# A change to a kernel

A Trainium2 kernel in raw Bass. Each change is traced through the code before it is run; then its result is given, and at the end why.

## The inputs

From the reference program:

~~~python
D_MODEL = 1024
BATCH = 1
SEQ = 512
DEPTH = 1
DEC_BATCH = 8
DEC_SEQ = 1
PAST_LEN = 4096
PAGE_SIZE = 128
N_META = 16
POOL_WIDTH = D_MODEL // 2
POOL_WINDOWS = (2, 4, 8, 16)
N_POOL_GROUPS = len(POOL_WINDOWS)
POOL_GROUP = POOL_WIDTH // N_POOL_GROUPS
POOL_STATE = max(POOL_WINDOWS) - 1
HEAD_DIM = 64
N_HEADS = (D_MODEL // 2) // HEAD_DIM
N_KV_HEADS = 2
GQA_GROUP = N_HEADS // N_KV_HEADS
ATTN_WIDTH = N_HEADS * HEAD_DIM
KV_WIDTH = N_KV_HEADS * HEAD_DIM
MIX_WIDTH = POOL_WIDTH + ATTN_WIDTH
IN_WIDTH = POOL_WIDTH + ATTN_WIDTH + 2 * KV_WIDTH
WINDOW = 128
BLOCK = 128
ROPE_DIM = HEAD_DIM // 4
ROPE_THETA = 500000.0
D_FF = ((8 * D_MODEL // 3 + 127) // 128) * 128
EPS = 1e-6
SCALE = HEAD_DIM ** -0.5
NEG_INF = -1e30
kernel_name = 'hymba_pool_swa_sink_macaron_step'
_drawn_inputs = setup_inputs
def setup_inputs(seed: int = 0) -> dict:
    key = jax.random.key(seed)
    ks = jax.random.split(key, 24)
    nrm = lambda k, shape, scale: scale * jax.random.normal(k, shape, jnp.float32)
    gain = lambda k, shape: 1.0 + 0.05 * jax.random.normal(k, shape, jnp.float32)
    n_win = min(WINDOW, PAST_LEN)
    return {
        'x_prompt': nrm(ks[0], (BATCH, SEQ, D_MODEL), 1.0),
        'x_sample': nrm(ks[1], (DEC_BATCH, DEC_SEQ, D_MODEL), 1.0),
        'state_pool': nrm(ks[2], (DEPTH, DEC_BATCH, POOL_STATE, POOL_WIDTH), 1.0),
        'cache_k': nrm(ks[3], (DEPTH, DEC_BATCH, n_win, N_KV_HEADS, HEAD_DIM), 1.0),
        'cache_v': nrm(ks[4], (DEPTH, DEC_BATCH, n_win, N_KV_HEADS, HEAD_DIM), 1.0),
        'meta_tokens': nrm(ks[5], (N_META, D_MODEL), 1.0),
        'ffn1_norm': gain(ks[6], (DEPTH, D_MODEL)),
        'ffn1_w_gate': nrm(ks[7], (DEPTH, D_MODEL, D_FF), D_MODEL ** -0.5),
        'ffn1_w_up': nrm(ks[8], (DEPTH, D_MODEL, D_FF), D_MODEL ** -0.5),
        'ffn1_w_down': nrm(ks[9], (DEPTH, D_FF, D_MODEL), D_FF ** -0.5),
        'mix_norm': gain(ks[10], (DEPTH, D_MODEL)),
        'w_in': nrm(ks[11], (DEPTH, D_MODEL, IN_WIDTH), D_MODEL ** -0.5),
        'q_norm': gain(ks[12], (DEPTH, HEAD_DIM)),
        'k_norm': gain(ks[13], (DEPTH, HEAD_DIM)),
        'attn_sinks': nrm(ks[14], (DEPTH, N_HEADS), 1.0),
        'pool_w': nrm(ks[15], (DEPTH, N_POOL_GROUPS, POOL_GROUP, POOL_GROUP), POOL_GROUP ** -0.5),
        'pool_scale': gain(ks[16], (DEPTH, POOL_WIDTH)),
        'w_out': nrm(ks[17], (DEPTH, MIX_WIDTH, D_MODEL), MIX_WIDTH ** -0.5),
        'ffn2_norm': gain(ks[18], (DEPTH, D_MODEL)),
        'ffn2_w_gate': nrm(ks[19], (DEPTH, D_MODEL, D_FF), D_MODEL ** -0.5),
        'ffn2_w_up': nrm(ks[20], (DEPTH, D_MODEL, D_FF), D_MODEL ** -0.5),
        'ffn2_w_down': nrm(ks[21], (DEPTH, D_FF, D_MODEL), D_FF ** -0.5),
    }
def setup_inputs(seed=0):
    import zlib
    import numpy as np
    out = dict(_drawn_inputs(seed))
    spreads = {}
    factors = {'q_norm': 8.0, 'attn_sinks': 8.0, 'ffn2_norm': 3.401}
    for name, (base, spread) in spreads.items():
        noise = np.random.default_rng([zlib.crc32(name.encode()), seed]).standard_normal(out[name].shape)
        drawn = base * np.exp(spread * noise) if base else spread * noise
        out[name] = __import__('jax').numpy.asarray(drawn.astype(out[name].dtype))
    for name, factor in factors.items():
        out[name] = (out[name] * factor).astype(out[name].dtype)
    return out
~~~

## The kernel

This version passes the check below. Parts that the changes do not touch are left out, as marked.

~~~python
import math
from contextlib import ExitStack
import numpy as np
import concourse.bass as bass
from concourse import mybir
ALU = mybir.AluOpType
ACT = mybir.ActivationFunctionType
F32 = mybir.dt.float32
F32R = mybir.dt.float32r
BF16 = mybir.dt.bfloat16
AX = mybir.AxisListType.X
P = 128
D = 1024
KD = D // P
F = 2816
KF = F // P
META, SEQ, NDEC = 16, 512, 8
TP = META + SEQ
NT = TP + NDEC
NH_ALL = NT // 2
NOUT = SEQ + NDEC
NH_OUT = NOUT // 2
HD = 64
HEADS, KVH = 8, 2
GQ = HEADS // KVH
# ... lines 26 to 37 left out
ROPE = HD // 4
# ... lines 39 to 45 left out
C_DSINK = C_SINK + HEADS
C_IDENT = C_DSINK + 1
# ... lines 48 to 55 stand in the diff
PAIRS = 3
DBLK = PAIRS * P
# ... lines 58 to 68 stand in the diff
PAIR1 = {"v", "q1", "q3"}
NORM_AT = (1, 2, 6)
# ... lines 71 to 83 left out
PLAN = (sequence(0), sequence(1))
def strassen(s, v):
    return 0 <= v < len(PLAN[s]) and PLAN[s][v][0] != "whole"
def part_of(f):
    return max(p for p in range(4) if FIRST[p] <= f)
def unit_no(s, v):
    return sum(strassen(t, w) for t in range(s + 1) for w in range(len(PLAN[t]) if t < s else v))
# ... lines 91 to 93 left out
        for v, unit in enumerate(PLAN[s]):
# ... lines 95 to 105 left out
ALL_PRODUCTS = (max(NUMBER[k] for k in NUMBER if k[0] == 0), len(NUMBER))
def product_no(s, v, name):
# ... lines 108 to 119 stand in the diff
def first_sums(s, v):
    return sum(strassen(t, w) and not sum_by_transfer(t, w)
               for t in range(s + 1) for w in range(len(PLAN[t]) if t < s else v))
def ahead(f):
    return f in [FIRST[p] + i for p in (1, 2, 3) for i in range(AHEAD)]
# ... lines 125 to 140 stand in the diff
    base = (nc.sbuf_base + 31) // 32 * 32
    ARENA = (nc.sbuf_usable_end - base) // 32 * 32 - 32
    ctx.enter_context(nc.sbuf_tensor("arena", [P, ARENA // 4], F32))
    def place(name, shape, dt=F32, offset=None):
        size = int(np.prod(shape[1:])) * (2 if dt == BF16 else 4)
        size = (size + 31) // 32 * 32
        o = at[0] if offset is None else offset
        if offset is None:
            at[0] += size
            assert at[0] <= ARENA, (name, at[0])
        return nc.alloc_sbuf_tensor_at(name, list(shape), dt, offset=base + o), o + size
    xT, _ = place("xT", [P, KD, NT])
    xhi_at = at[0]
    xhi7, _ = place("xhi7", [P, KC, 7 * NH_ALL], F32R)
    xlo_at = at[0]
    xlo7, _ = place("xlo7", [P, KC, 7 * NH_ALL], F32R)
    xfull, _ = place("xfull", [P, KC, 7 * NH_ALL], offset=xlo_at)
# ... lines 158 to 160 left out
    hhi7, _ = place("hhi7", [P, PAIRS, 7 * NH_ALL], F32R)
    hlo_at = at[0]
    hlo7, _ = place("hlo7", [P, PAIRS, 7 * NH_ALL], F32R)
    h_end = at[0]
    hfull7, _ = place("hfull7", [P, PAIRS, 7 * NH_ALL], offset=hlo_at)
    hhi, o = place("hhi", [P, 2 * PAIRS, NT], F32R, offset=h_at)
    assert o <= hlo_at
    hlo, _ = place("hlo", [P, 2 * PAIRS, NT], F32R, offset=hlo_at)
    hfull, hfull_end = place("hfull", [P, 2 * PAIRS, NT], offset=hlo_at)
# ... lines 170 to 172 left out
    wlo7, _ = place("wlo7", [P, 3, 7, BLK], F32R, offset=w_at)
    whi7_at = at[0]
    whi7, _ = place("whi7", [P, 2, 7, BLK], F32R)
# ... lines 176 to 180 left out
    rstd, _ = place("rstd", [P, NT])
    gate, _ = place("gate", [P, NT])
    hid2, _ = place("hid2", [P, 2, NT])
    hid = hid2[:, 0, :]
    upn, _ = place("upn", [P, NT])
    u2c, _ = place("u2c", [P, 2, NH_ALL])
    u4c, _ = place("u4c", [P, NH_ALL])
    fixed, _ = place("fixed", [P, N_FIXED])
    ones, _ = place("ones", [P, 1])
    headsel, _ = place("headsel", [P, 2])
    nrm, _ = place("nrm", [P, 2, 2 * BLKS])
# ... lines 192 to 198 stand in the diff
    small, _ = place("small", [P, 2, 32])
    nsink, _ = place("nsink", [P, HEADS + 1])
    ngain, _ = place("ngain", [P, 3 * KD])
# ... lines 202 to 204 left out
    sqx, o = place("sqx", [P, KD, NT], offset=o)
    o = h_at
    mhi, o = place("mhi", [P, KD, NOUT], F32R, offset=o)
# ... lines 208 to 214 stand in the diff
    assert o <= h_end
    zg, o = place("zg", [P, 2, NT], offset=xhi_end)
    zsq, o = place("zsq", [P, 2, NT], offset=o)
    partner, o = place("partner", [P, 2, NT], offset=o)
# ... lines 219 to 245 left out
    knrm, _ = place("knrm", [P, BLKS, P], offset=o)
# ... lines 247 to 253 left out
    ybuf, o = place("ybuf", [P, KD, NOUT], offset=xhi_at)
    assert o <= xlo_at
    pooled_out = hid2[:, 1, 0:NOUT]
    ps = ctx.enter_context(nc.psum_tensor("ps", [P, 8, 512], F32))
    pair = [ps[:, 0:2, :], ps[:, 2:4, :]]
# ... lines 259 to 280 left out
    unit_done = sem("unit_done")
    evacuated = sem("evacuated")
    consts_made = sem("consts_made")
    masks_loaded = sem("masks_loaded")
    spread = sem("spread")
# ... lines 286 to 298 left out
    silu_ready = sem("silu_ready")
    silu_scaled = sem("silu_scaled")
    hhi_ready = sem("hhi_ready")
    hmoved = sem("hmoved")
    std_made = sem("std_made")
    x_in_std = sem("x_in_std")
    seeded = sem("seeded")
    hsums_made = sem("hsums_made")
    hpair_hi = sem("hpair_hi")
    hpair_lo = sem("hpair_lo")
    dhi_ready = sem("dhi_ready")
    dlo_ready = sem("dlo_ready")
    d_loaded = [sem(f"d_loaded{q}") for q in range(4)]
    hlo_ready = sem("hlo_ready")
# ... lines 313 to 367 left out
    chain_taken = sem("chain_taken")
    up0_taken = sem("up0_taken")
# ... lines 370 to 372 left out
    hid_made = sem("hid_made")
    x_added = sem("x_added")
# ... lines 375 to 390 left out
    before = {}
    for i, u in enumerate(PAIR_USES):
        prev = [v for v in PAIR_USES[:i] if pair_of[v] == pair_of[u]]
        before[u] = E_USE[prev[-1]] + 1 if prev else 0
    filled = {u: i + 1 for i, u in enumerate(extra)}
    summed_at = {0: 4, 1: 7, 2: 9, 3: 10}
    STAGES = [dict(s=0, ua=U_A1, ea=E_A1, c0=0, n=NH_ALL), dict(s=1, ua=U_A2, ea=E_A2, c0=META, n=NH_OUT)]
# ... lines 398 to 405 left out
    def halves(tile2d, n):
        return tile2d.rearrange("p (s n) -> p s n", n=n)
# ... lines 408 to 435 left out
    def sum_step(s, f):
# ... lines 437 to 443 stand in the diff
        if ahead(f):
            return hid2[:, t, c0:c0 + 2 * n]
        return hfull7[:, t // 2, (t % 2) * 2 * n:(t % 2 + 1) * 2 * n] if SPREAD[p] else hfull[:, t, c0:c0 + 2 * n]
    def part_read(engine, s, p):
        if SPREAD[p]:
# ... lines 449 to 454 left out
    def _(sp):
# ... lines 456 to 463 left out
        def load_strassen(s, v):
            unit, r, w = PLAN[s][v], v % 3, width(s, v)
            if unit[0] == "gate":
                src = a[f"gu{s + 1}"][:, unit[1] * 4 * BLK:(unit[1] + 1) * 4 * BLK]
            else:
                at = (FIRST[unit[1]] * KD + unit[2] * 4 * PAIRS) * P
# ... lines 470 to 486 left out
        def load_whole(s, v):
# ... lines 488 to 493 left out
            at = (FIRST[p] * KD + 2 * q * t) * P
# ... lines 495 to 523 left out
        def send_partner(x):
# ... lines 525 to 527 left out
            half = ROPE // 2
# ... lines 529 to 536 left out
        for dst, src in ((ckT[:], a["ck"]), (cv[:], a["cv"]), (stT[:], a["state"])):
# ... lines 538 to 575 left out
    def _(pe):
        def product(c, dst, tiles, x, n, wait_k=None, ks=None, at=None, begin=0, end=None):
# ... lines 578 to 657 left out
        def plain_products_2():
# ... lines 659 to 661 left out
            def plain(j, ks=None, wait_k=None):
                if ks is None or ks[0] == 0:
                    pe.wait_ge(evacuated, E_A2 + j - 1)
# ... lines 665 to 672 left out
        def unit_product(s, v, name):
            n, g = STAGES[s]["n"], PLAN[s][v][0] == "gate"
            block, slot = PROD[name]
            dst = (chain_bank(s, v, n) if name in ("P1", "P6", "P5", "P3") else
# ... lines 677 to 679 left out
            for pr in range(pairs):
# ... lines 681 to 683 left out
                nc.tensor.matmul(dst, whi_t, mhi_t, start=(first and pr == 0), stop=False, skip_group_check=True)
                nc.tensor.matmul(dst, whi_t, mlo_t, start=False, stop=False, skip_group_check=True)
# ... lines 686 to 692 stand in the diff
            if v == 0 and s == 0:
                pe.wait_ge(evacuated, E_A1 + 2 * PLAIN[0] - 1)
            elif v == 1:
                pe.wait_ge(evacuated, STAGES[s]["ea"] + 2 * PLAIN[s])
# ... lines 697 to 704 stand in the diff
        def p7(s, v):
            if v == 0:
                pe.wait_ge(tlo_ready, KC * (s + 1))
            if PLAN[s][v][0] == "spread" and PLAN[s][v][2] == 0:
# ... lines 709 to 715 left out
        def p2(s, v):
            pe.wait_ge(p1_seeded, unit_no(s, v) + 1)
# ... lines 718 to 723 left out
        def p3(s, v):
            pe.wait_ge(u4_kept, unit_no(s, v) + 1)
            unit_product(s, v, "P3")
        def p4(s, v):
            pe.wait_ge(up1_taken, unit_no(s, v) + 1)
# ... lines 729 to 731 left out
        def down(s, v, d, ks=None, h=(0, 1)):
# ... lines 733 to 758 stand in the diff
        def units(s):
            for v, unit in enumerate(PLAN[s]):
                before_it = strassen(s, v - 1)
                if unit[0] == "whole":
                    q, t = unit[2], d_tiles(unit[1])
                    if q == 0:
                        down(s, v, 0, [0, 1])
# ... lines 766 to 778 stand in the diff
                        down(s, v, 7, None, (0,))
                        down(s, v, 7, None, (1,))
                    else:
                        down(s, v, 2 * q + 1)
# ... lines 783 to 794 left out
        def project(m, ks=None, wait_k=None):
            name = MIX[m]
            if ks is None or ks[0] == 0:
                if before[name]:
                    pe.wait_ge(evacuated, before[name])
# ... lines 800 to 835 left out
        half = [[0, 1, 2, 3], [4, 5, 6, 7]]
# ... lines 837 to 863 left out
        def pool_map(g):
            dst = use(f"P{g}")
# ... lines 866 to 870 left out
        def scores(i):
# ... lines 872 to 888 left out
            dst = [banks_of[i % 3][:, j // 2, (j % 2) * 2 * P:(j % 2 + 1) * 2 * P] for j in range(GQ)]
# ... lines 890 to 1021 left out
    def _(act):
        act.dma_start(fixed[:, 0:N_GAIN], a["fixed"][:, 0:N_GAIN]).then_inc(gains_loaded, 16)
        act.dma_start(fixed[:, N_GAIN:N_FIXED], a["fixed"][:, N_GAIN:N_FIXED]).then_inc(fixed_loaded, 16)
        def late_consts():
            act.dma_start(mask[:], a["masks"]).then_inc(masks_loaded, 16)
# ... lines 1027 to 1078 left out
        def hi_b(s, v):
            w = width(s, v)
            act.wait_ge(s2_made, unit_no(s, v) + 1)
            hi_slot_free(s, v, "P2")
            nc.scalar.copy(whi7[:, v % 2, 2:4, 0:w], full[:, v % 3, 2:4, 0:w]).then_inc(hi_ready[1], 1)
        def hi_c(s, v):
            w = width(s, v)
            act.wait_ge(s4_made, unit_no(s, v) + 1)
            hi_slot_free(s, v, "P4")
# ... lines 1088 to 1094 stand in the diff
            u, n = unit_no(s, v), STAGES[s]["n"]
            act.wait_ge(products, product_no(s, v, "P1"))
# ... lines 1097 to 1099 left out
        def keep_u2(s, v):
            u, n = unit_no(s, v), STAGES[s]["n"]
            act.wait_ge(products, product_no(s, v, "P6"))
            if u > 1:
                act.wait_ge(up0_taken, u - 1)
            nc.scalar.copy(u2c[:, u % 2, 0:n], chain_bank(s, v, n)).then_inc(u2_kept, 1)
# ... lines 1106 to 1111 left out
        def silu_0(s, v):
            n, c0 = STAGES[s]["n"], STAGES[s]["c0"]
            act.wait_ge(single_taken, unit_no(s, v) + 1)
            nc.scalar.activation(gate[:, c0:c0 + n], gate[:, c0:c0 + n], ACT.Silu).then_inc(silu0_ready, 1)
        def silu_1(s, v):
            n, c0 = STAGES[s]["n"], STAGES[s]["c0"]
            act.wait_ge(chain_taken, unit_no(s, v) + 1)
            nc.scalar.activation(gate[:, c0 + n:c0 + 2 * n], gate[:, c0 + n:c0 + 2 * n], ACT.Silu
# ... lines 1120 to 1129 stand in the diff
        def move_tile(s, f):
            n, t = STAGES[s]["n"], f - FIRST[part_of(f)]
            act.wait_ge(hid_made, hids(s, f))
            part_read(act, s, part_of(f) - 1)
            nc.scalar.copy(hfull7[:, 0, t * 2 * n:(t + 1) * 2 * n], tile_of(s, f)).then_inc(hmoved, 1)
        def pair_hi(s, f):
            n, k = STAGES[s]["n"], (f - FIRST[part_of(f)]) // 2
            act.wait_ge(hsums_made, 3 * (pair_no(s, f) + 1))
            nc.scalar.copy(hhi7[:, k, 0:7 * n], hfull7[:, k, 0:7 * n]).then_inc(hpair_hi, 1)
        def plain_silu(s, f):
            n, c0 = STAGES[s]["n"], STAGES[s]["c0"]
            act.wait_ge(evacuated, STAGES[s]["ea"] + 2 * f + 1)
            nc.scalar.activation(gate[:, c0:c0 + 2 * n], gate[:, c0:c0 + 2 * n], ACT.Silu).then_inc(silu_ready, 1)
        def tiles_hi(s, v):
            kind, f = PLAN[s][v][0:2]
            if kind != "gate":
                return
            if f in (FIRST[3] + AHEAD,):
# ... lines 1148 to 1154 stand in the diff
            return f - 3 if kind == "gate" and f in PAIR_SPLIT else None
        def units(s):
            for v, unit in enumerate(PLAN[s]):
                kind, f = unit[0:2]
                u_before, more = strassen(s, v - 1), v + 1 < len(PLAN[s])
# ... lines 1160 to 1162 left out
                if kind == "whole":
# ... lines 1164 to 1167 left out
                        d_split_hi(s, v + 1)
                    elif more:
# ... lines 1170 to 1175 stand in the diff
                            tile_hi(s, KF - 1)
                    if unit[1] == 3:
                        for d in (2 * q, 2 * q + 1):
                            end_down(s, d)
                    continue
# ... lines 1181 to 1200 stand in the diff
                    move_tile(s, f - 2)
                    move_tile(s, f - 1)
# ... lines 1203 to 1205 left out
                if kind == "gate" and f == KF - 1:
                    act.wait_ge(up0_taken, unit_no(s, v))
                    act.wait_ge(chain_taken, unit_no(s, v))
                    seed_x(s, 0)
                    seed_x(s, 1)
        def seed_x(s, d):
# ... lines 1212 to 1218 stand in the diff
        def end_down(s, d):
            if d + 2 < KD:
                seed_x(s, d + 2)
            if s == 0:
                if d >= 6:
                    split_hi(U_IN + d - 6)
                act.wait_ge(x_added, x_updates(0, 3) + d + 1)
                x_hi(xhi[:, d, :], d, 1, 0, NH_ALL)
                square(1, d, 0, NH_ALL)
            elif d + 1 < KD:
                act.wait_ge(x_added, x_updates(1, 3) + d + 1)
                act.dma_start(a["o_y"][:, d * NOUT:(d + 1) * NOUT], ybuf[:, d, :]).then_inc(y_sent[d % 2], 16)
            else:
                for h in range(2):
                    cols = slice(h * NH_OUT, (h + 1) * NH_OUT)
                    act.wait_ge(x_added, x_updates(1, 3) + d + 1 + h)
                    act.dma_start(a["o_y"][:, d * NOUT + h * NH_OUT:d * NOUT + (h + 1) * NH_OUT],
                                  ybuf[:, d, cols]).then_inc(y_sent[1], 16)
# ... lines 1237 to 1249 left out
        for k in range(KD):
# ... lines 1251 to 1257 stand in the diff
        nc.scalar.activation(warm[:, :], eps[:, :], ACT.Sqrt).then_inc(warmed, 1)
# ... lines 1259 to 1261 left out
        norm_keep(0, 0, NH_ALL)
# ... lines 1263 to 1273 stand in the diff
        plain_silu(0, 2)
# ... lines 1275 to 1283 stand in the diff
        def split_next(m):
            split_hi(U_IN + m + 2)
        def spread_z(x):
            c0, n = (0, NH_ALL) if x == 0 else (META, NH_OUT)
            act.wait_ge(evacuated, E_USE[MIX[x + (x > 0)]] + 1)
# ... lines 1289 to 1384 left out
        for d in range(KD):
            if d:
                split_hi(U_OUT + d + 2)
            act.wait_ge(evacuated, E_OUT + d + 1)
# ... lines 1389 to 1399 left out
                hi_a(1, 0)
# ... lines 1401 to 1407 stand in the diff
    @block.vector
    def _(dve):
# ... lines 1410 to 1463 left out
        def weight_sums(s, v):
            k, u, r, w = 16 * (slot_uses(s, v) + 1), unit_no(s, v), v % 3, width(s, v)
            dve.wait_ge(a_loaded[r], k)
            dve.wait_ge(b_loaded[r], k)
            if sum_by_transfer(s, v):
                dve.wait_ge(g_added[r], 16 * (transfer_sums(s, v) + 1))
            else:
                dve.wait_ge(c_loaded[r], k)
                nc.vector.tensor_tensor(full[:, r, 1:5:3, 0:w], full[:, r, 1:5:3, 0:w], full[:, r, 0:7:6, 0:w], ALU.add
                                        ).then_inc(added, 1)
                dve.wait_ge(added, first_sums(s, v) + 1)
            nc.vector.tensor_tensor(full[:, r, 2, 0:w], full[:, r, 1, 0:w], full[:, r, 6, 0:w], ALU.add
                                    ).then_inc(s2_made, 1)
            dve.wait_ge(s2_made, u + 1)
            nc.vector.tensor_tensor(full[:, r, 5, 0:w], full[:, r, 2, 0:w], full[:, r, 3, 0:w], ALU.add
                                    ).then_inc(s4_made, 1)
        def weight_lo(s, v, g):
            b, w = (slice(0, 2), slice(2, 4), slice(4, 7))[g], width(s, v)
            dve.wait_ge(hi_ready[g], unit_no(s, v) + 1)
            if g < 2:
                dve.wait_ge((s2_made, s4_made)[g], unit_no(s, v) + 1)
            nc.vector.tensor_tensor(wlo7[:, v % 3, b, 0:w], full[:, v % 3, b, 0:w],
# ... lines 1486 to 1492 stand in the diff
                  for v in range(len(PLAN[s]))] for s in range(2)]
        def up_tile_read(s, v):
            if v and PLAN[s][v - 1][0] == "spread":
                dve.wait_ge(x_added, x_updates(s, PLAN[s][v - 1][1]) + 3 * (PLAN[s][v - 1][2] + 1))
            elif gates[s][v]:
                dve.wait_ge(hid_made, gates[s][v])
# ... lines 1499 to 1504 left out
        def take_up0(s, v):
            u, n, c0 = unit_no(s, v), STAGES[s]["n"], STAGES[s]["c0"]
            dve.wait_ge(products, product_no(s, v, "P4"))
            nc.vector.tensor_tensor(upn[:, c0:c0 + n], pair_bank(s, v, n), u2c[:, u % 2, 0:n], ALU.add
                                    ).then_inc(up0_taken, 1)
        def take_chain(s, v):
            n, c0, unit = STAGES[s]["n"], STAGES[s]["c0"], PLAN[s][v]
            cols = slice(c0 + n, c0 + 2 * n)
            dve.wait_ge(products, product_no(s, v, "P3"))
            if unit[0] == "gate":
                nc.vector.tensor_tensor(gate[:, cols], chain_bank(s, v, n), rstd[:, cols], ALU.mult
                                        ).then_inc(chain_taken, 1)
            else:
                x_d = xT[:, 2 * unit[2], cols]
                nc.vector.scalar_tensor_tensor(out=x_d, in0=chain_bank(s, v, n), scalar=-0.5, in1=x_d, op0=ALU.mult,
                                               op1=ALU.add).then_inc(chain_taken, 1)
        def take_single(s, v):
            n, c0, unit = STAGES[s]["n"], STAGES[s]["c0"], PLAN[s][v]
# ... lines 1523 to 1534 stand in the diff
        def make_hid(s, v):
            u, c0, n, f = unit_no(s, v), STAGES[s]["c0"], STAGES[s]["n"], PLAN[s][v][1]
            cols, p = slice(c0, c0 + 2 * n), part_of(f)
            if p and f == FIRST[p] + AHEAD:
                part_read(dve, s, p - 1)
            dve.wait_ge(silu0_ready, gates[s][v] + 1)
            dve.wait_ge(silu1_ready, gates[s][v] + 1)
            dve.wait_ge(up1_taken, u + 1)
            dve.wait_ge(up0_taken, u + 1)
            nc.vector.tensor_tensor(tile_of(s, f), upn[:, cols], gate[:, cols], ALU.mult).then_inc(hid_made, 1)
        def add_odd(s, v):
# ... lines 1546 to 1548 left out
            dve.wait_ge(up0_taken, u + 1)
            x_d = xT[:, 2 * q + 1, cols]
            nc.vector.scalar_tensor_tensor(out=x_d, in0=upn[:, cols], scalar=0.5, in1=x_d, op0=ALU.mult, op1=ALU.add
                                           ).then_inc(x_added, 3)
        def x_to_std(s, d):
            n, c0 = STAGES[s]["n"], STAGES[s]["c0"]
            cols = slice(c0, c0 + 2 * n)
            dve.wait_ge(std_made, s + 1)
            nc.vector.tensor_tensor(xT[:, d, cols], xT[:, d, cols], std[:, cols], ALU.mult).then_inc(x_in_std, 1)
        def make_std(s):
            n, c0 = STAGES[s]["n"], STAGES[s]["c0"]
            cols = slice(c0, c0 + 2 * n)
            nc.vector.reciprocal(std[:, cols], rstd[:, cols]).then_inc(std_made, 1)
# ... lines 1562 to 1568 stand in the diff
            nc.vector.tensor_tensor(t[:, 4:6, :], t[:, 0:4:3, :], t[:, 1:2, :].to_broadcast([P, 2, n]), ALU.subtract
                                    ).then_inc(hsums_made, 1)
            dve.wait_ge(hsums_made, e + 1)
            nc.vector.scalar_tensor_tensor(out=t[:, 6, :], in0=t[:, 3, :], scalar=-1.0, in1=t[:, 4, :], op0=ALU.mult,
                                           op1=ALU.subtract).then_inc(hsums_made, 1)
            dve.wait_ge(hsums_made, e + 2)
            nc.vector.scalar_tensor_tensor(out=t[:, 1, :], in0=t[:, 2, :], scalar=-1.0, in1=t[:, 6, :], op0=ALU.mult,
                                           op1=ALU.subtract).then_inc(hsums_made, 1)
        def pair_lo(s, f):
            n, k = STAGES[s]["n"], (f - FIRST[part_of(f)]) // 2
            dve.wait_ge(hpair_hi, pair_no(s, f) + 1)
            for left, right in ((0, 4 * n), (4 * n, 7 * n)):
                nc.vector.tensor_tensor(hlo7[:, k, left:right], hfull7[:, k, left:right],
                                        hhi7[:, k, left:right].bitcast(F32), ALU.subtract).then_inc(hpair_lo, 1)
# ... lines 1583 to 1595 stand in the diff
            n, c0 = STAGES[s]["n"], STAGES[s]["c0"]
# ... lines 1597 to 1603 stand in the diff
            dve.wait_ge(root_ready, i)
            nc.vector.reciprocal(dst, src).then_inc(inv_ready, 1)
# ... lines 1606 to 1627 stand in the diff
                cols, out = slice(META + h * n, META + (h + 1) * n), slice(h * n, (h + 1) * n)
                if h:
                    dve.wait_ge(unit_done, U_END)
                else:
                    dve.wait_ge(half_done, 1)
                nc.vector.scalar_tensor_tensor(out=ybuf[:, KD - 1, out], in0=pair[1][:, h, 0:n], scalar=-0.5,
                                               in1=rstd[:, cols], op0=ALU.mult, op1=ALU.mult).then_inc(x_added, 1)
        def next_tile(d):
            if d >= 6:
                split_lo(U_IN + d - 6)
            dve.wait_ge(x_added, x_updates(0, 3) + d + 1)
            x_lo(xlo[:, d, :], xhi[:, d, :], d, d, 1, 0, NH_ALL)
            if d:
                add_square(1, d, 0, NH_ALL)
# ... lines 1642 to 1676 stand in the diff
                u_before = strassen(s, v - 1)
                if u_before:
                    take_up1(s, v - 1)
                if kind == "whole":
# ... lines 1681 to 1698 left out
                if u_before:
                    if kind == "gate":
                        take_up0(s, v - 1)
                    if PLAN[s][v - 1][0] == "gate":
                        make_hid(s, v - 1)
                    else:
# ... lines 1705 to 1719 stand in the diff
            dve.wait_ge(whi_ready if j == 2 else first_hi, c + 1 if j == 2 else 2 * j + c + 1)
# ... lines 1721 to 1730 left out
        nc.vector.tensor_scalar(ngain[:, :], gains[:, 0:3 * KD], -1.0, None, ALU.mult).then_inc(ngain_made, 1)
        for k in range(1, KD):
# ... lines 1733 to 1735 left out
            nc.vector.tensor_tensor(sqx[:, 0, :], sqx[:, 0, :], sqx[:, k, :], ALU.add).then_inc(sqx_summed, 1)
# ... lines 1737 to 1746 left out
        plain_gate(0, 0, pair[0])
# ... lines 1748 to 1759 stand in the diff
        split_lo(6)
        weight_lo(0, 0, 0)
        weight_lo(0, 0, 1)
# ... lines 1763 to 1775 stand in the diff
        def split_next(m):
            split_lo(U_IN + m + 2)
        def scaled(m, dst, c0, n):
            dve.wait_ge(unit_done, U_IN + m + 1)
            nc.vector.tensor_tensor(halves(dst, n), pair[pair_of[MIX[m]]][:, :, 0:n],
                                    halves(rstd[:, c0:c0 + 2 * n], n), ALU.mult).then_inc(evacuated, 1)
# ... lines 1782 to 1785 left out
        def rotate(x):
# ... lines 1787 to 1793 left out
            if x == 0:
                dve.wait_ge(rot_ready, 1)
                dve.wait_ge(spread, 3)
# ... lines 1797 to 1966 left out
        for d in range(KD):
            dve.wait_ge(unit_done, U_OUT + d + 1)
            x_d = halves(xT[:, d, META:NT], NH_OUT)
            nc.vector.tensor_tensor(x_d, outpair[d % 2][:, :, 0:NH_OUT], x_d, ALU.add).then_inc(evacuated, 1)
# ... lines 1971 to 1981 left out
            if d == 4:
                weight_sums(1, 0)
                weight_lo(1, 0, 0)
        invert(6, nrm[:, 1, 0:BLKS], nrm[:, 0, 0:BLKS])
        weight_lo(1, 0, 2)
        dve.wait_ge(rstd_ready, 3)
# ... lines 1988 to 1994 stand in the diff
        def add_blocks(s):
            for v, unit in enumerate(PLAN[s]):
                if not sum_by_transfer(s, v):
                    continue
# ... lines 1999 to 2001 left out
                else:
                    at = (FIRST[unit[1]] * KD + unit[2] * 4 * PAIRS) * P
# ... lines 2004 to 2006 left out
                pool.dma_start(full[:, r, 1:5:3, 0:w], src[:, 0:4:3, :], accum_op=ALU.add).then_inc(g_added[r], 16)
        add_blocks(0)
        pool.wait_ge(unit_done, U_IN)
# ... lines 2010 to 2015 left out
        def window_sums(g):
# ... lines 2017 to 2020 left out
            for s in range(steps + 1):
                dst = wsum[:, (g + steps - s) % 2, :]
# ... lines 2023 to 2028 left out
        for x in range(5):
# ... lines 2030 to 2037 left out
            dst = hid[:, :] if x == 0 else qT[:, x - 1, :]
# ... lines 2039 to 2063 left out
def constants():
    eye = np.eye(P, dtype=np.float32)
    half = ROPE // 2
# ... lines 2067 to 2078 left out
def kernel(**inputs):
# ... lines 2080 to 2110 left out
    for i in (1, 2):
# ... lines 2112 to 2114 left out
        down = src(f"ffn{i}_w_down", KF, P, KD, P).transpose(1, 2, 0, 3)
# ... lines 2116 to 2138 left out
~~~

## The check

Each version is built for the chip and then run in the instruction-level simulator with its race detector on. The run must end, and the outputs must be finite and agree with the reference within bounds. A version can fail by a data race, a semaphore race, a deadlock, NaN or inf, wrong values, a read of memory that it has not written, or a refusal by the build. The simulator fills memory that was never written with NaN and refuses most reads of bytes that still belong to an earlier tile.

## Change 1, to the kernel above

~~~diff
--- before.py
+++ after.py
@@ -48,8 +48,8 @@
 N_FIXED = C_IDENT + P
 RAW = 3
 PLAIN = (4, 1)
-FIRST = (0, 4, 10, 16, 22)
-SPREAD = (False, True, True, False)
+FIRST = (0, 6, 12, 18, 22)
+SPREAD = (True, True, True, False)
 AHEAD = 2
 KC = KD // 2
 BLK = KC * P
@@ -58,11 +58,11 @@
 IN_UNITS, OUT_UNITS = 10, KD
 U_A1 = 0
 U_D1 = U_A1 + 2 * PLAIN[0]
-U_IN = U_D1 + 2 * KD
+U_IN = U_D1 + KD
 U_OUT = U_IN + IN_UNITS
 U_A2 = U_OUT + OUT_UNITS
 U_D2 = U_A2 + 2 * PLAIN[1]
-U_END = U_D2 + 2 * KD
+U_END = U_D2 + KD
 PROD = {"P1": (0, 0), "P7": (1, 5), "P6": (2, 6), "P2": (3, 2), "P5": (4, 4), "P3": (5, 3), "P4": (6, 1)}
 MIX = ["k", "v", "q0", "q1", "q2", "q3", "u0", "u1", "u2", "u3"]
 PAIR_USES = ["k", "v", "q0", "q1", "q2", "q3", "u0", "u1", "P0", "u2", "P1", "u3", "P2", "P3"]
@@ -108,12 +108,12 @@
     return NUMBER[s, v, name]
 def slot_uses(s, v):
     return sum(strassen(t, w) and w % 3 == v % 3 for t in range(s + 1) for w in range(len(PLAN[t]) if t < s else v))
-PAIR_SPLIT = [FIRST[p] + i for p in (1, 2) for i in (3, 5, 7)]
+PAIR_SPLIT = [FIRST[p] + i for p in (0, 1, 2) for i in (3, 5, 7)]
 def sum_by_transfer(s, v):
     if not (strassen(s, v) and strassen(s, v - 1) and strassen(s, v - 2)):
         return False
     kind, f = PLAN[s][v][0:2]
-    return kind == "spread" or FIRST[1] + AHEAD < f < FIRST[3] + AHEAD and PLAN[s][v - 1][0] == "gate"
+    return kind == "spread" or f < FIRST[3] + AHEAD and PLAN[s][v - 1][0] == "gate"
 def transfer_sums(s, v):
     return sum(sum_by_transfer(t, w) and w % 3 == v % 3
                for t in range(s + 1) for w in range(len(PLAN[t]) if t < s else v))
@@ -125,16 +125,16 @@
 def hids(s, f):
     return (KF - PLAIN[0]) * s + f - PLAIN[s] + 1
 def whole_unit(s, p, d):
-    return (U_D1, U_D2)[s] + KD * (p == 3) + d
+    return (U_D1, U_D2)[s] + d
 def xbank_no(s, v):
     left = v
     while strassen(s, left):
         left += 1
     return 0 if (left - 1 - v) % 2 else 6
 def x_updates(s, p):
-    return (8 + 2 * 12 + 8) * s + (0, 8, 20, 32)[p]
+    return (3 * 12 + 8) * s + 12 * p
 def split_no(c):
-    return c - (2 * KD if c >= U_IN else 0)
+    return c - (KD if c >= U_IN else 0)
 def build(nc, a):
     ctx = ExitStack()
     at = [0]
@@ -192,7 +192,8 @@
     qnrm, _ = place("qnrm", [P, 2, GQ * QT * KVH])
     dnrm, _ = place("dnrm", [HD, 2])
     eps64, _ = place("eps64", [P, 1])
-    mask, _ = place("mask", [P, 2, 2 * P])
+    mask, _ = place("mask", [P, 2, 2 * P], offset=at[0])
+    std, _ = place("std", [P, NT])
     eps, _ = place("eps", [P, 1])
     warm, _ = place("warm", [P, 1])
     dsum, _ = place("dsum", [P, NDEC])
@@ -208,7 +209,6 @@
     mlo, m_end = place("mlo", [P, KD, NOUT], F32R, offset=o)
     prob, o = place("prob", [P, 2, GQ, 2 * P], offset=m_end)
     sqsum, o_t4 = place("sqsum", [P, NT], offset=max(m_end, hfull_end))
-    std, _ = place("std", [P, NT], offset=max(m_end, hfull_end))
     t4, o_sq = place("t4", [P, KC, NH_ALL], offset=o_t4)
     assert o <= o_sq
     sq, o = place("sq", [P, NT], offset=o_sq)
@@ -437,7 +437,7 @@
         b = FIRST[part_of(f)]
         return f - b
     def pair_no(s, f):
-        return 2 * PAIRS * s + PAIRS * (part_of(f) - 1) + (f - FIRST[part_of(f)]) // 2
+        return 3 * PAIRS * s + PAIRS * part_of(f) + (f - FIRST[part_of(f)]) // 2
     def tile_of(s, f):
         n, c0, p = STAGES[s]["n"], STAGES[s]["c0"], part_of(f)
         t = f - FIRST[p]
@@ -686,7 +686,7 @@
                 last = nc.tensor.matmul(dst, wlo_t, mhi_t, start=False, stop=(pr == pairs - 1), skip_group_check=True)
             last.then_inc(products, 1)
         def h_pairs(s, v, half):
-            pe.wait_ge(hpair_lo, 2 * PAIRS * (2 * s + PLAN[s][v][1]) - 1 + half)
+            pe.wait_ge(hpair_lo, 2 * PAIRS * (3 * s + PLAN[s][v][1] + 1) - 1 + half)
         def p1(s, v):
             u = unit_no(s, v)
             pe.wait_ge(lo_ready[0], u + 1)
@@ -697,8 +697,6 @@
             elif strassen(s, v - 1):
                 pe.wait_ge(chain_taken, u - 1)
                 pe.wait_ge(up0_taken, u - 1)
-            elif v:
-                pe.wait_ge(x_added, x_updates(s, 0) + 7)
             if PLAN[s][v][0] == "spread" and PLAN[s][v][2] == 0:
                 h_pairs(s, v, 0)
             unit_product(s, v, "P1")
@@ -733,26 +731,19 @@
             n, c0, p = STAGES[s]["n"], STAGES[s]["c0"], PLAN[s][v][1]
             t, dst = d_tiles(p), pair[d % 2]
             if ks is None or ks[0] == 0:
-                pe.wait_ge(dlo_ready, 4 * (2 * s + (p == 3)) + d // 2 + 1)
+                pe.wait_ge(dlo_ready, 4 * s + d // 2 + 1)
+                pe.wait_ge(seeded, KD * s + d + 1)
                 if d == 0:
-                    pe.wait_ge(chain_taken, unit_no(s, v) - 1)
-                    pe.wait_ge(up0_taken, unit_no(s, v) - 1)
-                    pe.wait_ge(hlo_ready, 10 * s + (8 if p == 3 else 4))
-                elif d == 1 and p == 0:
-                    pe.wait_ge(evacuated, STAGES[s]["ea"] + 2 * PLAIN[s])
-                elif p == 0:
-                    pe.wait_ge(x_added, x_updates(s, p) + d - 1)
-                if p == 3:
-                    pe.wait_ge(seeded, KD * s + d + 1)
+                    pe.wait_ge(hlo_ready, t * s + 2)
             whi_t, wlo_t = d_hi(s, v), d_of(wlo7, s, v)
             for k in ks or range(t):
-                if p == 3 and d == 0 and k >= t - 2:
-                    pe.wait_ge(hlo_ready, 10 * s + 4 + k + 1)
+                if d == 0 and k >= 2:
+                    pe.wait_ge(hlo_ready, t * s + k + 1)
                 cols = slice(((d % 2) * t + k) * P, ((d % 2) * t + k + 1) * P)
                 for i, (w, x) in enumerate(((whi_t, hhi), (whi_t, hlo), (wlo_t, hhi))):
                     for half in h:
                         last = nc.tensor.matmul(dst[:, half, 0:n], w[:, cols], x[:, k, c0 + half * n:c0 + (half + 1) * n],
-                                                start=(p == 0 and k == 0 and i == 0), stop=(k == t - 1 and i == 2),
+                                                start=False, stop=(k == t - 1 and i == 2),
                                                 skip_group_check=True)
             if not ks or ks[-1] == t - 1:
                 last.then_inc(half_done if h == (0,) else unit_done, 1)
@@ -766,13 +757,10 @@
                         p3(s, v - 1)
                         down(s, v, 0, [2])
                         p4(s, v - 1)
-                        if unit[1] == 3:
-                            down(s, v, 0, list(range(3, t - 1)))
-                            down(s, v, 1, list(range(t - 3)))
-                            down(s, v, 0, [t - 1])
-                            down(s, v, 1, [t - 3, t - 2, t - 1])
-                            continue
-                        down(s, v, 0, list(range(3, t)))
+                        down(s, v, 1, [0, 1])
+                        down(s, v, 0, [3])
+                        down(s, v, 1, [2, 3])
+                        continue
                     else:
                         down(s, v, 2 * q)
                     if s and unit[1] == 3 and q == 3:
@@ -1088,7 +1076,7 @@
             nc.scalar.copy(whi7[:, v % 2, 4:7, 0:w], full[:, v % 3, 4:7, 0:w]).then_inc(hi_ready[2], 1)
         def d_split_hi(s, v):
             _, p, q = PLAN[s][v]
-            act.wait_ge(d_loaded[q], 16 * (2 * s + (p == 3) + 1))
+            act.wait_ge(d_loaded[q], 16 * (s + 1))
             hi_slot_free(s, v, "P6")
             nc.scalar.copy(d_hi(s, v), d_of(full, s, v)).then_inc(dhi_ready, 1)
         def seed_p1(s, v):
@@ -1120,10 +1108,7 @@
                                  ).then_inc(silu1_ready, 1)
         def tile_hi(s, f):
             n, c0, t = STAGES[s]["n"], STAGES[s]["c0"], f - FIRST[part_of(f)]
-            if f < PLAIN[s]:
-                act.wait_ge(evacuated, STAGES[s]["ea"] + 2 * f + 2)
-            else:
-                act.wait_ge(hid_made, hids(s, f))
+            act.wait_ge(hid_made, hids(s, f))
             if ahead(f):
                 part_read(act, s, part_of(f) - 1)
             nc.scalar.copy(hhi[:, t, c0:c0 + 2 * n], tile_of(s, f)).then_inc(hhi_ready, 1)
@@ -1148,7 +1133,7 @@
                 tile_hi(s, f - 2)
                 tile_hi(s, f - 1)
             elif PLAN[s][v - 1][0] == "gate" and v and not SPREAD[part_of(f - 1)] and f - 1 != FIRST[3] + 1:
-                if part_of(f - 1) == 0 or f - 1 > FIRST[3] + 1:
+                if f - 1 > FIRST[3] + 1:
                     tile_hi(s, f - 1)
         def pair_to_split(s, v):
             kind, f = PLAN[s][v][0:2]
@@ -1170,6 +1155,9 @@
                         hi_a(s, v + 1)
                         hi_b(s, v + 1)
                         hi_c(s, v + 1)
+                    if q == 0 and s == 0:
+                        act.wait_ge(x_in_std, KD)
+                        late_consts()
                     if q == 0:
                         silu_1(s, v - 1)
                         if unit[1] == 3:
@@ -1181,20 +1169,18 @@
                 seed_p1(s, v)
                 if gate_before:
                     silu_0(s, v - 1)
-                u2_first = v > 0 and not u_before
                 if strassen(s, v + 1):
                     hi_a(s, v + 1)
                     if pair_to_split(s, v) is not None:
                         pair_hi(s, pair_to_split(s, v))
-                    if u2_first:
-                        keep_u2(s, v)
+                    elif s == 0 and v == 0:
+                        pair_hi(s, 0)
                     hi_b(s, v + 1)
                 else:
                     d_split_hi(s, v + 1)
                 if gate_before:
                     silu_1(s, v - 1)
-                if not u2_first:
-                    keep_u2(s, v)
+                keep_u2(s, v)
                 if v == 0:
                     t4_hi(s, STAGES[s]["n"])
                 if kind == "gate" and f in (FIRST[1] + 2, FIRST[2] + 2):
@@ -1212,7 +1198,9 @@
             n, c0 = STAGES[s]["n"], STAGES[s]["c0"]
             if d == 0:
                 act.wait_ge(x_added, x_updates(s, 3))
-            elif d > 1:
+            elif d == 1:
+                act.wait_ge(evacuated, STAGES[s]["ea"] + 2 * PLAIN[s])
+            else:
                 act.wait_ge(x_added, x_updates(s, 3) + d - 1)
             nc.scalar.activation(pair[d % 2][:, :, 0:n], halves(xT[:, d, c0:c0 + 2 * n], n), ACT.Copy, scale=-2.0
                                  ).then_inc(seeded, 1)
@@ -1251,7 +1239,6 @@
             nc.scalar.activation(sqx[:, k, :], xT[:, k, :], ACT.Square).then_inc(sqx_ready, 1)
             if k == 1:
                 split_hi(2)
-        late_consts()
         for pr in range(KC):
             x_even(pr, 0, 0, NH_ALL)
         act.wait_ge(warmed, 1)
@@ -1263,11 +1250,9 @@
         t_hi(0, 1, NH_ALL)
         plain_silu(0, 0)
         split_hi(4)
-        tile_hi(0, 0)
         plain_silu(0, 1)
         split_hi(5)
         t_hi(0, 2, NH_ALL)
-        tile_hi(0, 1)
         hi_a(0, 0)
         split_hi(6)
         hi_b(0, 0)
@@ -1275,9 +1260,7 @@
         hi_c(0, 0)
         split_hi(7)
         t_hi(0, 3, NH_ALL)
-        tile_hi(0, 2)
         plain_silu(0, 3)
-        tile_hi(0, 3)
         units(0)
         norm_root(1)
         norm_keep(1, 0, NH_ALL)
@@ -1401,7 +1384,6 @@
         norm_root(2)
         norm_keep(2, META, NH_OUT)
         plain_silu(1, 0)
-        tile_hi(1, 0)
         units(1)
         for r in range(2):
             act.wait_ge(y_sent[r], 16 * (KD // 2 + r))
@@ -1486,7 +1468,7 @@
                                     whi7[:, v % 2, b, 0:w].bitcast(F32), ALU.subtract).then_inc(lo_ready[g], 1)
         def d_split_lo(s, v):
             _, p, q = PLAN[s][v]
-            dve.wait_ge(dhi_ready, 4 * (2 * s + (p == 3)) + q + 1)
+            dve.wait_ge(dhi_ready, 4 * s + q + 1)
             nc.vector.tensor_tensor(d_of(wlo7, s, v), d_of(full, s, v), d_hi(s, v).bitcast(F32), ALU.subtract
                                     ).then_inc(dlo_ready, 1)
         gates = [[sum(PLAN[t][w][0] == "gate" for t in range(s + 1) for w in range(len(PLAN[t]) if t < s else v))
@@ -1523,12 +1505,17 @@
             cols = slice(c0, c0 + n)
             dve.wait_ge(products, product_no(s, v, "P2"))
             if unit[0] == "gate":
-                if gates[s][v]:
+                if v:
                     dve.wait_ge(hid_made, gates[s][v])
+                else:
+                    dve.wait_ge(evacuated, STAGES[s]["ea"] + 2 * PLAIN[s])
                 nc.vector.tensor_tensor(gate[:, cols], single_bank(n), rstd[:, cols], ALU.mult
                                         ).then_inc(single_taken, 1)
             else:
-                dve.wait_ge(x_added, x_updates(s, unit[1]))
+                if unit[1]:
+                    dve.wait_ge(x_added, x_updates(s, unit[1]))
+                else:
+                    dve.wait_ge(x_in_std, KD * s + 2 * (unit[2] + 1))
                 x_d = xT[:, 2 * unit[2], cols]
                 nc.vector.scalar_tensor_tensor(out=x_d, in0=single_bank(n), scalar=-0.5, in1=x_d, op0=ALU.mult,
                                                op1=ALU.add).then_inc(single_taken, 1)
@@ -1562,7 +1549,9 @@
         def pair_sums(s, f):
             n, k, e = STAGES[s]["n"], (f - FIRST[part_of(f)]) // 2, 3 * pair_no(s, f)
             t = hfull7[:, k, 0:7 * n].rearrange("p (b n) -> p b n", n=n)
-            if k == 0:
+            if f < PLAIN[s]:
+                dve.wait_ge(evacuated, STAGES[s]["ea"] + 2 * f + 2)
+            elif k == 0 and part_of(f):
                 dve.wait_ge(hmoved, 2 * (2 * s + part_of(f)))
             else:
                 dve.wait_ge(hid_made, hids(s, f))
@@ -1583,13 +1572,15 @@
         def tile_lo(s, f):
             n, c0, p = STAGES[s]["n"], STAGES[s]["c0"], part_of(f)
             cols, t = slice(c0, c0 + 2 * n), f - FIRST[p]
-            dve.wait_ge(hhi_ready, 10 * s + (f if p == 0 else 4 + t) + 1)
+            dve.wait_ge(hhi_ready, (KF - FIRST[3]) * s + t + 1)
             nc.vector.tensor_tensor(hlo[:, t, cols], tile_of(s, f), hhi[:, t, cols].bitcast(F32), ALU.subtract
                                     ).then_inc(hlo_ready, 1)
         def plain_gate(s, f, banks):
             n, c0 = STAGES[s]["n"], STAGES[s]["c0"]
             cols = slice(c0, c0 + 2 * n)
             dve.wait_ge(unit_done, STAGES[s]["ua"] + 2 * f + 1)
+            if f:
+                dve.wait_ge(evacuated, STAGES[s]["ea"] + 2 * f)
             nc.vector.tensor_tensor(halves(gate[:, cols], n), banks[:, :, 0:n], halves(rstd[:, cols], n), ALU.mult
                                     ).then_inc(evacuated, 1)
         def plain_hid(s, f, banks):
@@ -1597,7 +1588,7 @@
             cols = slice(c0, c0 + 2 * n)
             dve.wait_ge(unit_done, STAGES[s]["ua"] + 2 * f + 2)
             dve.wait_ge(silu_ready, PLAIN[0] * s + f + 1)
-            nc.vector.scalar_tensor_tensor(out=halves(hfull[:, f, cols], n), in0=banks[:, :, 0:n], scalar=-1.0,
+            nc.vector.scalar_tensor_tensor(out=halves(tile_of(s, f), n), in0=banks[:, :, 0:n], scalar=-1.0,
                                            in1=halves(gate[:, cols], n), op0=ALU.mult, op1=ALU.mult
                                            ).then_inc(evacuated, 1)
         def invert(i, dst, src):
@@ -1606,22 +1597,11 @@
         def add_down(s, p, d):
             n, c0 = STAGES[s]["n"], STAGES[s]["c0"]
             cols = slice(c0, c0 + 2 * n)
-            x_d = xT[:, d, cols]
-            dst = x_d
-            if p == 0:
-                dve.wait_ge(x_in_std, KD * s + d + 1)
-            else:
-                dve.wait_ge(x_added, x_updates(s, p))
-            if s and p == 3:
-                dst = ybuf[:, d, :]
+            dst = ybuf[:, d, :] if s else xT[:, d, cols]
             dve.wait_ge(unit_done, whole_unit(s, p, d) + 1)
-            if p == 3:
-                nc.vector.scalar_tensor_tensor(out=halves(dst, n), in0=pair[d % 2][:, :, 0:n], scalar=-0.5,
-                                               in1=halves(rstd[:, cols], n), op0=ALU.mult, op1=ALU.mult
-                                               ).then_inc(x_added, 1)
-            else:
-                nc.vector.scalar_tensor_tensor(out=halves(dst, n), in0=pair[d % 2][:, :, 0:n], scalar=-0.5,
-                                               in1=halves(x_d, n), op0=ALU.mult, op1=ALU.add).then_inc(x_added, 1)
+            nc.vector.scalar_tensor_tensor(out=halves(dst, n), in0=pair[d % 2][:, :, 0:n], scalar=-0.5,
+                                           in1=halves(rstd[:, cols], n), op0=ALU.mult, op1=ALU.mult
+                                           ).then_inc(x_added, 1)
         def last_down():
             n = NH_OUT
             for h in range(2):
@@ -1642,35 +1622,21 @@
         def whole_step(s, v):
             _, p, q = PLAN[s][v]
             if q == 0:
-                d_split_lo(s, v + 1)
                 take_chain(s, v - 1)
-                if p == 0:
-                    x_to_std(s, 0)
-                    x_to_std(s, 1)
                 take_up0(s, v - 1)
                 make_hid(s, v - 1)
-                if p == 3:
-                    tile_lo(s, KF - 1)
-            elif q == 3 and v + 1 < len(PLAN[s]):
-                weight_sums(s, v + 1)
-            elif q < 3 and p == 0:
+                tile_lo(s, KF - 1)
                 d_split_lo(s, v + 1)
             add_down(s, p, 2 * q)
-            if 0 < q < 3 and p == 3:
+            if 0 < q < 3:
                 d_split_lo(s, v + 1)
-            if s == 0 and p == 3:
+            if s == 0:
                 next_tile(2 * q)
-            if q < 3 and p == 0:
-                x_to_std(s, 2 * q + 2)
-                x_to_std(s, 2 * q + 3)
-            if q == 3 and v + 1 < len(PLAN[s]):
-                weight_lo(s, v + 1, 0)
-                weight_lo(s, v + 1, 1)
-            if s and p == 3 and q == 3:
+            if s and q == 3:
                 last_down()
             else:
                 add_down(s, p, 2 * q + 1)
-            if s == 0 and p == 3:
+            if s == 0:
                 next_tile(2 * q + 1)
         def units(s):
             for v, (kind, f, *_) in enumerate(PLAN[s]):
@@ -1705,15 +1671,23 @@
                         add_odd(s, v - 1)
                 if kind == "gate" and f in PAIR_SPLIT:
                     pair_lo(s, f - 3)
+                if s == 0 and v == 0:
+                    pair_lo(s, 0)
                 if kind == "gate" and f + 1 in PAIR_SPLIT:
                     pair_sums(s, f - 1)
+                if kind == "spread" and PLAN[s][v][1] == 0 and (s == 0 or PLAN[s][v][2] > 1):
+                    x_to_std(s, 2 * PLAN[s][v][2])
+                    x_to_std(s, 2 * PLAN[s][v][2] + 1)
+                if s and v == 0:
+                    for d in range(4):
+                        x_to_std(s, d)
                 take_single(s, v)
                 if kind == "spread":
                     continue
                 if f == FIRST[3] + 2:
                     tile_lo(s, f - 2)
                     tile_lo(s, f - 1)
-                elif (v and f - 1 < FIRST[1]) or f - 1 > FIRST[3] + 1:
+                elif f - 1 > FIRST[3] + 1:
                     tile_lo(s, f - 1)
         def piece_lo(c, j):
             lo, hi = PIECES[j]
@@ -1748,12 +1722,11 @@
         t_lo(0, 1, n)
         plain_hid(0, 0, pair[1])
         split_lo(4)
-        tile_lo(0, 0)
         plain_gate(0, 1, turn)
         t_sums(0, 2, 0, 0, n)
         plain_hid(0, 1, nsum)
         split_lo(5)
-        tile_lo(0, 1)
+        pair_sums(0, 1)
         weight_sums(0, 0)
         t_lo(0, 2, n)
         plain_gate(0, 2, pair[0])
@@ -1763,13 +1736,11 @@
         t_sums(0, 3, 0, 0, n)
         plain_hid(0, 2, pair[1])
         split_lo(7)
-        tile_lo(0, 2)
         t_lo(0, 3, n)
         weight_lo(0, 0, 2)
         plain_gate(0, 3, pair[0])
         make_std(0)
         plain_hid(0, 3, pair[1])
-        tile_lo(0, 3)
         units(0)
         invert(2, nrm[:, 1, 0:BLKS], nrm[:, 0, 0:BLKS])
         dve.wait_ge(rstd_ready, 2)
@@ -1988,7 +1959,6 @@
         plain_gate(1, 0, outpair[0])
         make_std(1)
         plain_hid(1, 0, outpair[1])
-        tile_lo(1, 0)
         units(1)
     @block.gpsimd
     def _(pool):
~~~

### Trace

1. The hunks in order.
   - Constants: `FIRST` becomes (0,6,12,18,22) and `SPREAD[0]` becomes True. `U_IN` and `U_END` count `KD` whole units per stage.
   - `PAIR_SPLIT`, `sum_by_transfer`, `whole_unit`, `x_updates`, `split_no`, `pair_no`: new counts.
   - `mask` and `std` share one place; `std` leaves `max(m_end, hfull_end)`.
   - PE: `h_pairs`, `p1`, `down`, and the order of the first whole unit.
   - ACT: `d_loaded` count, `tile_hi`, `late_consts` moved, `pair_hi(s, 0)` added, `keep_u2` order, a wait in `seed_x`.
   - DVE: `dhi_ready` count, `take_single`, `pair_sums`, `tile_lo`, `plain_gate`, `plain_hid`, `add_down`, `whole_step`, `units`, and the opening sequence.

2. Pair counters. Each stage has three spread parts of three pairs, so `pair_no` is 9s+3p+k. `pair_lo` adds 2 per pair, so part p of stage 0 ends at 6(p+1). `h_pairs` asks for `2 * PAIRS * (3 * s + p + 1) - 1 + half`: 5 and 6 for p=0, 17 and 18 for p=2, 23 and 24 for s=1, p=0. `pair_sums` adds 3, and `pair_hi` waits for 3*(pair_no+1). These agree.

3. Is every pair of part 0 made in stage 0? Tiles 0 to 3 are plain. `pair_sums(0, 1)` is explicit, f=4 calls `pair_sums(0, 3)`, and f=6 calls `pair_sums(0, 5)`. The splits are `pair_hi(s, 0)` and `pair_lo(s, 0)` at v=0, then f=5 for pair 1 and f=7 for pair 2. In stage 1, f=2, 4, 6 sum and f=3, 5, 7 split. All three pairs appear once and in order.

4. Are the plain tiles visible to `pair_sums`? In stage 0, f=1 waits `evacuated` E_A1+4 and f=3 waits E_A1+8, the increments of `plain_hid`. In stage 1, `pair_sums(1, 1)` waits `hid_made`, raised by tile 1's write. `take_single(1, 0)` already waited `evacuated` E_A2+2, which is tile 0's write. Covered. For part 1 or 2 with k=0 the wait is `hmoved` 2*(2s+p): 2, 4, then 6, 8, matching four moves per stage.

5. Memory under `hfull7`. Let offsets count from `hlo_at`. A pair of `hfull7` takes 7*268*4 = 7504 bytes, so pair 1 is 7504 to 15008 and pair 2 is 15008 to 22512. `hfull` ends at 6*536*4 = 12864. With `hhi7` of 22512 bytes before it, `m_end` is 33280-22512 = 10768, so `sqsum` is 12864 to 15008 and `t4` is 15008 to 19296.
   The old `std` would lie in blocks 5 and 6 of pair 1, which `pair_sums(0, 3)` now writes. The move removes that.
   Does tile 4 in pair 2 overwrite `t4` too soon? `make_hid(0, 0)` waits `up1_taken` and `up0_taken`. `p4` waits `up1_taken`, and at v=0 also `t4lo_ready`, which follows the last reading of `t4`. Which product feeds `take_up1` is left out, but P4's own place as the last product of the unit supports the order. Pair 1 stops exactly where `t4` starts.

6. `mask` lies under `std`: 2*256*4 = 2048 bytes inside 536*4 = 2144. Can the mask DMA land while `std` is still read? ACT does `act.wait_ge(x_in_std, KD)` before `late_consts()`. Stage 0 calls `x_to_std` twice in each of four spread units, giving 8, each increment after its read. The DMA therefore follows all reads.
   In stage 1 `make_std(1)` follows `plain_gate(1, 0, ...)`, which waits for `unit_done` past the mix and output projection. The mask's readers belong to attention before that. Space grows by 96 bytes; the total cannot be formed.

7. x in std units. `take_single` for p=0 waits `x_in_std` KD*s+2*(q+1). Stage 0 has 2, 4, 6, 8 done before q=0..3. Stage 1 makes 4 at v=0, then q=2 gives 6 and q=3 gives 8; totals 12, 14, 16 cover 10, 12, 14, 16. Later parts wait `x_updates` = 44s+12p. A stage adds 36 from `add_odd` and 8 from the whole units: 44. Agrees.

8. Is `gate` safe without the `tile_lo` waits? `plain_gate` f>0 now waits `evacuated` EA+2f, the previous `plain_hid`, which read `gate`. `take_single` at v=0 waits EA+2*PLAIN. Closed.

9. Part 3. Tiles 18 to 21 are four, so `t`=4. `tile_hi` runs for 18 and 19 at f=20, for 20 at f=21, and for 21 in the whole unit; `tile_lo` does likewise. `hhi_ready` asks 4s+t+1. `hlo_ready` asks 4s+2 at the start and 4s+k+1 for k=2, 3. The PE order is d=0 [0,1], P3, d=0 [2], P4, d=1 [0,1], d=0 [3], d=1 [2,3]; only d=0 waits for tile 21, before d=1 reads it. `unit_done` counts d=0 then d=1, as `whole_unit` expects.
   DVE takes the chain, finishes tile 21, then `d_split_lo(s, v + 1)` and `add_down`. ACT does the weight split and `silu_1` without needing `add_down`. No cycle appears.

10. Accumulating onto a seed. The Trainium skill's PSUM page says a matmul without the first flag adds to ScalarE data only where the written bit is set. `down` now always has `start=False`, and part 0's `start=True` whole units are gone. Are the bits of columns 0:n set in banks 0 to 3?
    In stage 0 the plain units last wrote `pair[1]`. Unit parity: 30 Strassen units before the whole ones gives `xbank_no(0, 0)` = 0 (29 is odd), and 33 in stage 1 gives 6. The last unit is on 6 and the one before on 0, so units keep writing at bank 0.
    In stage 1 the last write to banks 2 and 3 is by units on `outpair`, whose definition is left out. `seed_x` at d=1 waits `evacuated` ea+2*PLAIN, and the old `down` did the same for d=1, which fits a plain unit being the last user of those banks. A full 0:n write there sets the bits. The printed lines show no fault but do not prove it.

11. Bank reuse. v=0 of stage 0 sits on bank 0 and waits E_A1+7, the evacuation of plain gate 3 from `pair[0]`. `seed_x(s, 0)` follows ACT's waits on `up0_taken` and `chain_taken` for the unit before the last, so removing the same waits from `down` loses nothing: `seeded` carries them. `seed_x` at d waits `x_added` x_updates+d-1, the evacuation of d-2.

12. `sum_by_transfer` now includes f=6 and f=7 in stage 0, from v=2, and f=3 on in stage 1. `first_sums`, `transfer_sums` and `add_blocks` all call the same function, so counts follow. `d_loaded` is 16*(s+1), one load per q per stage; `dlo_ready` is 4s+q+1.

13. At v=0 DVE's `pair_lo(0, 0)` waits for ACT's `pair_hi(0, 0)`, which comes after `hi_a(0, 1)` and needs only `hsums_made` 3, made before `units(0)`. No wait returns to `pair_lo`.

14. Weighing: the counts agree with the new plan and the overlays were moved where pair 1 would have met them. The riskiest new access is the mask DMA over `std`, closed by `act.wait_ge(x_in_std, KD)`. The remaining doubt is the written bits under the stage 1 seed and the unseen lines of `sequence`. The forecast is a pass.

Verdict before the run: it passes the check (chance of passing: 77 in 100).

### Result

The version passed the check. It also gave the right result on a Trainium2 chip.

## Why change 1 passed

A near version failed with a data race:

~~~text
RaceCondition: Single-core race (core 0)
WRITE(gate_68) without proper synchronization with prior op READ(gate_68) which is DVE instruction #46, but this WRITE is only synchronized with DVE instructions through #44.
Prior Instruction I-10145 : DVE TensorScalarPtr wait:S[silu_ready]>=1 out=[dt.float32@hfull7_57_set:[[5628, 128], [1, 536]]] in=[dt.float32@ps_set+1024:[[4096, 128], [512, 2], [1, 268]], -1, dt.float32@gate_68_set:[[536, 128], [1, 536]]] op0=AluOpType.mult reverse0=False op1=AluOpType.mult reverse1=False apply_transpose=False is_tensor_scalar_addr=False is_scalar_tensor_tensor=True is_tensor_tensor_scan=False negate_second_output=False  update:S[evacuated]++1
[cut]
~~~

From that version to this one:

~~~diff
--- before.py
+++ after.py
@@ -1506,6 +1506,8 @@
             dve.wait_ge(products, product_no(s, v, "P2"))
             if unit[0] == "gate":
-                if gates[s][v]:
+                if v:
                     dve.wait_ge(hid_made, gates[s][v])
+                else:
+                    dve.wait_ge(evacuated, STAGES[s]["ea"] + 2 * PLAIN[s])
                 nc.vector.tensor_tensor(gate[:, cols], single_bank(n), rstd[:, cols], ALU.mult
                                         ).then_inc(single_taken, 1)
@@ -1578,4 +1580,6 @@
             cols = slice(c0, c0 + 2 * n)
             dve.wait_ge(unit_done, STAGES[s]["ua"] + 2 * f + 1)
+            if f:
+                dve.wait_ge(evacuated, STAGES[s]["ea"] + 2 * f)
             nc.vector.tensor_tensor(halves(gate[:, cols], n), banks[:, :, 0:n], halves(rstd[:, cols], n), ALU.mult
                                     ).then_inc(evacuated, 1)
~~~

The weakest place is `gate`, one buffer that successive plain tiles share. `plain_hid(s, f)` reads it and `plain_gate(s, f + 1)` overwrites the same columns, both on DVE. Before the change, `tile_lo(0, 0)` stood between them. It waited `hhi_ready`, raised by `tile_hi`, which itself waited for `plain_hid`'s `evacuated` increment. The change removes that chain.

The new line is `dve.wait_ge(evacuated, STAGES[s]["ea"] + 2 * f)`. Count 2f is the increment of `plain_hid(s, f - 1)`, so the read has finished.

The near version lacks it. Its message names a READ of `gate_68` by I-10145, with `wait:S[silu_ready]>=1`, `evacuated` as its update, and output at the start of `hfull7`: this is `plain_hid(0, 0)`. The WRITE is not named; it is likely `plain_gate(0, 1)`. It was ordered only through DVE instruction #44, and the read is #46.

The other hunk guards `take_single` at v=0. In stage 0, `pair_sums(0, 3)` already waits E_A1+8. In stage 1 the old `hid_made` wait asks for 18, all from stage 0; the new `else` waits there for `plain_hid(1, 0)` itself (not run separately).

The deciding rule, that issue order on DVE does not order this write after the read, comes from the message.

The trace in hindsight. The forecast was right. Step 8 decided it: it asked what replaced the `tile_lo` waits and closed both uses of `gate` with the lines that the near version lacks.

Step 7 is false for stage 1: "A stage adds 36 from `add_odd` and 8 from the whole units: 44". Stage 1 adds 36 plus seven `add_down` and two in `last_down`, which is 45. Stage 0's 44, the only base that `x_updates` carries forward, is right.

Step 5's "`m_end` is 33280-22512 = 10768" is false: `place` rounds each size up to 32 bytes, so `hhi7` takes 22528 and `m_end` is 10752. `hfull` ends later, at 12864, so the overlay argument stands.

Step 10 guessed at `outpair` and the unit banks; step 12 rested on the left-out `sequence`; step 5 leaned on the product order, partly left out. The simulator and chip results settle the outcome of the seed doubt in step 10.

To carry over. When a change removes a step between two instructions of one engine that share a buffer, list the waits that the step carried and find, by count, the wait that now orders the next overwrite after the last read.
